# A change to a kernel

A Trainium2 kernel in raw Bass. Each change is traced through the code before it is run; then its result is given, and at the end why.

## The inputs

From the reference program:

~~~python
D_MODEL = 1024
BATCH = 1
SEQ = 256
DEPTH = 2
N_GROUPS = 4
GROUP_HEADS = 4
GROUP_WIDTH = D_MODEL // N_GROUPS
HEAD_DIM = GROUP_WIDTH // GROUP_HEADS
MIX_WIDTH = N_GROUPS * GROUP_WIDTH
CONV_WIDTH = 3
RWKV_DECAY_RANK = 64
RWKV_ICLR_RANK = 64
RWKV_GATE_RANK = 128
RWKV_GN_EPS = 64e-5
RET_CHUNK = 128
MLA_Q_RANK = 384
MLA_KV_RANK = 128
MLA_NOPE = 64
MLA_ROPE = 32
MLA_V = 64
ATTN_BLOCK = 128
D_FF = 2816
ROPE_BASE = 10000.0
NORM_EPS = 1e-6
MAX_POS_OFFSET = 4096
IN_SPLITS = (
    GROUP_WIDTH, GROUP_WIDTH, GROUP_WIDTH,
    GROUP_WIDTH, GROUP_WIDTH, GROUP_WIDTH,
    RWKV_DECAY_RANK, RWKV_DECAY_RANK,
    RWKV_ICLR_RANK, RWKV_ICLR_RANK,
    RWKV_GATE_RANK,
    GROUP_WIDTH, GROUP_WIDTH, GROUP_WIDTH, GROUP_WIDTH,
    MLA_Q_RANK, MLA_KV_RANK + MLA_ROPE,
)
IN_WIDTH = sum(IN_SPLITS)
N_MIXERS = 2
N_POOL_LAYERS = (DEPTH + 1) // 2
N_DN_LAYERS = DEPTH // 2
RMS_EPS = 1e-6
POOL_WINDOWS = (2, 4, 8, 16)
POOL_GROUPS = len(POOL_WINDOWS)
DN_CONV = 4
def setup_inputs(seed=0):
    out = dict(first_inputs(seed))
    for name, value in second_inputs(seed + 1).items():
        if name != "x":
            out[name + "_2"] = value
    return out
def setup_inputs(seed=0):
    import zlib
    import numpy as np
    out = dict(_drawn_inputs(seed))
    spreads = {}
    factors = {'rwkv_w2_f': 22.199,
     'rwkv_w2_b': 8.0,
     'rwkv_a2_b': 2.682,
     'rwkv_k_k': 87.629,
     'rwkv_lnx_b': 5.166,
     'ret_gn_g': 3.316,
     'mla_q_a_norm': 8.0,
     'mla_kv_a_norm': 4.969,
     'moe_router_b_2': 5.485,
     'rwkv_k_a': 2.718,
     'rwkv_lnx_g': 2.687}
    for name, (base, spread) in spreads.items():
        noise = np.random.default_rng([zlib.crc32(name.encode()), seed]).standard_normal(out[name].shape)
        drawn = base * np.exp(spread * noise) if base else spread * noise
        out[name] = __import__('jax').numpy.asarray(drawn.astype(out[name].dtype))
    for name, factor in factors.items():
        out[name] = (out[name] * factor).astype(out[name].dtype)
    return out
~~~

## The kernel

This version passes the check below. Parts that the changes do not touch are left out, as marked.

~~~python
from contextlib import ExitStack
import numpy as np
import concourse.bass as bass
from concourse import mybir
F32 = mybir.dt.float32
F32R = mybir.dt.float32r
BF16 = mybir.dt.bfloat16
I32 = mybir.dt.int32
U32 = mybir.dt.uint32
ALU = mybir.AluOpType
ACT = mybir.ActivationFunctionType
AX = mybir.AxisListType
# ... lines 13 to 18 left out
FF = 2816
EF = 3584
GW = 256
FG = FF // GW
EG = EF // GW
E = 8
IN_W = 3488
TILE = C * GW
RAW = 6
SPLIT = 3
# ... lines 29 to 69 left out
    for b in (1, 2, 4, 8, 16, 32):
        low.append((i[:, None] // (2 * b) == i[None, :] // (2 * b)) & ((i[:, None] // b) % 2 == 1)
                   & ((i[None, :] // b) % 2 == 0))
    j = np.arange(64)
    put("low64", np.tile(np.concatenate([m[:64, :64] for m in low], 1), (2, 1)))
    put("up64", np.tile(np.concatenate([m[:64, :64].T for m in low], 1), (2, 1)))
    put("strict_low64", np.tile(j[:, None] > j[None, :], (2, 1)))
    put("strict_up64", np.tile(j[:, None] < j[None, :], (2, 1)))
    put("incl_low64", np.tile(j[:, None] >= j[None, :], (2, 1)))
    put("incl_up64", np.tile(j[:, None] <= j[None, :], (2, 1)))
    put("incl_up", blk & (i[:, None] <= i[None, :]))
    r = np.zeros((P, P))
    for h in range(2):
        for j in range(32):
            r[h * 64 + 32 + j, h * 64 + j] = -1
            r[h * 64 + j, h * 64 + 32 + j] = 1
    put("rot64", r)
    r = np.zeros((96, 96))
    for j in range(16):
        r[64 + 16 + j, 64 + j] = -1
        r[64 + j, 64 + 16 + j] = 1
    put("rot96", r)
    put("reset", np.tile((np.arange(S) % 64 != 0)[None], (P, 1)))
    inv = np.zeros((P, 2), np.float32)
    inv[:, 0] = np.power(np.float32(10000.0), -(i % 32).astype(np.float32) / np.float32(32))
    inv[64:96, 1] = np.power(np.float32(10000.0), -((i[64:96] - 64) % 16).astype(np.float32) / np.float32(16))
    put("inv", inv)
    put("tri", i[:, None] < i[None, :])
    put("iota", np.tile(i[None], (P, 1)))
    sm = np.zeros((P, 16), np.float32)
    sm[:, SMALL["eps"]] = EPS
    sm[:, SMALL["gn_eps"]] = 64e-5
    sm[:, SMALL["half_pi"]] = np.pi / 2
    sm[:, SMALL["one"]] = 1.0
    put("small", sm)
    return c
def vectors(inputs):
    rows = [np.asarray(inputs[name])[l].reshape(n, P) for l in range(DEPTH) for name, n in LAYER_VECS]
    rows += [np.asarray(inputs[name]).reshape(n, P) for name, n in SECOND_VECS]
    return np.ascontiguousarray(np.concatenate(rows, 0).T)
def retention_decay():
    i = np.arange(S)
    g = np.log(1.0 - 2.0 ** (-5.0 - np.arange(4)))
    return np.exp(g[:, None, None] * np.abs(i[None, :, None] - i[None, None, :])).astype(np.float32)
BAND_W = S + P
def pool_bands():
    t = np.arange(S)
    bands = np.zeros((P, 4, BAND_W), np.float32)
    for g, width in enumerate((2, 4, 8, 16)):
        back = t[None, :] - t[:, None]
        m = np.where((back >= 0) & (back < width), 1.0 / np.minimum(t + 1, width)[None, :], 0.0) - np.eye(S)
        bands[:, g, 0:S] = m[0:P]
        bands[:, g, S:] = m[P:, P:]
# ... lines 123 to 129 stand in the diff
               "rk_std", "rk_kx", "rk_vps", "rk_ab", "rk_mLB", "rk_mtok", "rk_mMK", "rk_eLT", "rk_eLB", "rk_etok",
               "rk_eMK", "rk_X", "rk_Xsb", "rk_wu", "rk_wsb", "rk_usb", "rk_h", "rk_gp", "rk_gsb", "rk_s",
               "rk_ssb", "rk_prodd", "rk_bonus", "rk_y", "rk_dev", "rk_sqd", "rk_yn", "rk_yT"]
SOLVE_FLAGS = ["sol_T0", "sol_T1", "sol_TT0", "sol_TT1", "sol_y0", "sol_y1", "sol_ysb0", "sol_ysb1", "sol_z0", "sol_z1"]
SECOND_FLAGS = ["pooled", "pool_u0", "pool_u", "pool_m", "pool_hi", "pool_w", "pool_r", "x_final", "narrow_in", "narrow_hi", "narrow_lo", "narrow_sum", "narrow_row", "narrow_done", "dn_z0", "dn_z", "dn_sp", "dn_tap", "dn_gc", "dn_eg",
                "dn_tail", "dn_conv", "dn_silu", "dn_sq", "dn_ss", "dn_rt", "dn_gr", "dn_unit", "dn_turned",
                "dn_taken", "dn_diag", "dn_spread", "dn_gram", "dn_L", "dn_Lt", "dn_LTs", "dn_qks", "dn_qkt", "dn_qkTs",
                "dn_dec", "dn_exp", "dn_w", "dn_u", "dn_ws", "dn_us", "dn_a", "dn_as", "dn_r", "dn_rs", "dn_s",
                "dn_o", "dn_sqd", "dn_on", "dn_oT", "dn_om", "dn_om2", "dn_or", "dn_hi", "sel", "ranks", "top", "top_exp", "picked", "pick_turned", "gathered", "gather_hi",
                "bank_read", "y_made", "y_taken", "back"]
WORK = 10368
LAYER_PLAN = ['ffn1', 'mix_in', 'rwkv', 'out', 'ffn2']
APART = ("rwkv", "dn_in", "dn_core")
SECOND_PLAN = ['pool', 'ffn3', 'dn_in', 'dn_core', 'dn_out', 'route', 'moe', 'final2']
def build(nc, a, out):
    with ExitStack() as ctx:
        def sb(name, shape, dt=F32):
            return ctx.enter_context(nc.sbuf_tensor(name, shape, dt))
        def sem(name):
            return ctx.enter_context(nc.semaphore(name))
        con = sb("con", [P, NCONST])
        x = sb("x", [P, TT, D])
        vec = sb("vec", [P, DEPTH * NLV + NSV])
        raw = sb("raw", [P, RAW, TILE])
        whi = sb("whi", [P, SPLIT, TILE], F32R)
        wlo = sb("wlo", [P, SPLIT, TILE], F32R)
        xboth = sb("xboth", [P, C, 2, S], F32R)
        xhi, xlo = xboth[:, :, 0, :], xboth[:, :, 1, :]
        hhi = sb("hhi", [P, 2, 2, S], F32R)
        hlo = sb("hlo", [P, 2, 2, S], F32R)
        work = sb("work", [P, WORK])
        U = sb("U", [P, 32, S])
        rope = sb("rope", [P, 4, S])
        pos = sb("pos", [P, S], I32)
        turn = sb("turn", [P, TT, P])
        nar_row = sb("nar_row", [16, S])
        tiny = sb("tiny", [P, 128])
        dn_tiny = sb("dn_tiny", [P, 288])
        dn_rows = sb("dn_rows", [P, 16])
        nar = sb("nar", [P, C * 16])
        nar_hi = sb("nar_hi", [P, C * 16], F32R)
        nar_lo = sb("nar_lo", [P, C * 16], F32R)
        ids = sb("ids", [1, 16], I32)
        idx_u = sb("idx_u", [P, TT, E], U32)
        zero = sb("zero", [P, HALF], BF16)
        ps = ctx.enter_context(nc.psum_tensor("ps", [P, 8, HALF], F32))
        def const(name, lo=0, n=None, p=P):
            s, w = CONST[name]
            return con[0:p, s + lo:s + lo + (w if n is None else n)]
        def small(name, p=P):
            return const("small", SMALL[name], 1, p)
        sil = work[:, 0:2 * 512].rearrange("p (a b) -> p a b", a=2)
        hid = work[:, 1024:1536]
        xs = work[:, 1536:1536 + TT * D].rearrange("p (t d) -> p t d", t=TT)
        raw_landed = [sem(f"raw_landed{i}") for i in range(RAW)]
        raw_free = [sem(f"raw_free{i}") for i in range(RAW)]
        hi_ready = [sem(f"hi_ready{i}") for i in range(RAW)]
        far_landed = [sem(f"far_landed{i}") for i in range(FAR)]
        far_free = [sem(f"far_free{i}") for i in range(FAR)]
        split_ready = [sem(f"split_ready{i}") for i in range(SPLIT)]
# ... lines 190 to 203 left out
        staged = [sem(f"stage{i}") for i in range(max(len(LAYER_FLAGS), len(SECOND_FLAGS)))]
        for names in (LAYER_FLAGS, SECOND_FLAGS):
# ... lines 206 to 211 left out
        def take(eng, s, n=1):
            eng.wait_ge(s, n)
            eng.sem_clear(s)
# ... lines 215 to 222 left out
        def raw_slot(n):
            return raw[:, n % RAW, :], raw_landed[n % RAW], raw_free[n % RAW]
# ... lines 225 to 229 left out
        def load_apart(sp, n, src):
            take(sp, raw_free[n % RAW])
            dst = raw[:, n % RAW, :].rearrange("p (c a f) -> p c a f", c=C, a=2)
            for i in range(2):
                sp.dma_start(dst[:, :, i, :], src[:, :, 3 * i * P:(3 * i + 1) * P]).then_inc(raw_landed[n % RAW], 16)
        def cols(w, row0, col0, width=GW, blocks=C):
            return w[bass.ds(row0, blocks * P), bass.ds(col0, width)].rearrange("(c p) f -> p c f", p=P)
        def split_hi(act, n, width=TILE, landed=16, slot_of=raw_slot):
# ... lines 238 to 240 left out
            act.copy(whi[:, n % SPLIT, 0:width], buf[:, 0:width]).then_inc(hi_ready[n % RAW], 1)
        def split_lo(dve, n, width=TILE, slot_of=raw_slot):
            buf, _, free_ = slot_of(n)
            dve.tensor_tensor(wlo[:, n % SPLIT, 0:width], buf[:, 0:width], whi[:, n % SPLIT, 0:width],
                              ALU.subtract).then_inc(split_ready[n % SPLIT], 1)
# ... lines 246 to 304 left out
        def norm_vector(dve, gain, first):
            scale_vector(dve)
            for c in range(C):
# ... lines 308 to 310 left out
                dve.scalar_tensor_tensor(out=xlo[:, c, :], in0=turned_x(c, first), scalar=gain(c), in1=xhi[:, c, :],
                                         op0=ALU.mult, op1=ALU.subtract).then_inc(f["xt_ready"], 1)
# ... lines 313 to 345 left out
        def enter_vector(dve, gain, splits=None):
            for c in range(C):
# ... lines 348 to 352 left out
                dve.scalar_tensor_tensor(out=xlo[:, c, :], in0=turned_x(c, FFN_BANK), scalar=gain(c), in1=xhi[:, c, :],
                                         op0=ALU.mult, op1=ALU.subtract).then_inc(f["xt_ready"], 1)
# ... lines 355 to 423 left out
        def refill_vector(dve, n):
            take(dve, hi_ready[(n - 1 + SPLIT) % RAW])
            split_lo(dve, n - 1 + SPLIT)
        PASSES = ((whi, 0), (wlo, 0), (whi, 1))
        def take_split(pe, n):
            take(pe, split_ready[n % SPLIT])
        def wide_fresh(pe, n, first_bank):
            take_split(pe, n)
            wait_xt(pe, 0)
            for c in range(C):
                for b in range(2):
# ... lines 435 to 437 left out
                    pe.matmul(ps[:, first_bank + b, :], whi[:, n % SPLIT, at], xboth[:, c].rearrange("p a t -> p (a t)"),
                              start=(c == 0), stop=False, skip_group_check=True)
                    mm = pe.matmul(ps[:, first_bank + b, 0:S], wlo[:, n % SPLIT, at], xhi[:, c, :], start=False,
                                   stop=(c == C - 1), skip_group_check=True)
            return mm
        def wide(pe, n, first_bank):
            take_split(pe, n)
            for b in range(2):
                for c in range(C):
                    pe.matmul(ps[:, first_bank + b, :], whi[:, n % SPLIT, c * GW + b * P:c * GW + (b + 1) * P],
                              xboth[:, c].rearrange("p a t -> p (a t)"), start=(c == 0), stop=False, skip_group_check=True)
                for c in range(C):
                    mm = pe.matmul(ps[:, first_bank + b, 0:S], wlo[:, n % SPLIT, c * GW + b * P:c * GW + (b + 1) * P],
# ... lines 451 to 525 left out
        def ffn_vector(dve, n, groups):
            def add_hi(dst, first_bank):
                return dve.tensor_tensor(two(dst), two_parts(first_bank)[0], two(dst), ALU.add)
            def refill(m):
                take(dve, hi_ready[m % RAW])
# ... lines 531 to 541 left out
            def make_hidden(q):
# ... lines 543 to 546 left out
                dve.tensor_tensor(hlo[:, q], two(hid), hhi[:, q], ALU.subtract).then_inc(hid_ready[q], 1)
# ... lines 548 to 587 left out
        def start_vector(dve):
            for i in range(RAW):
                dve.sem_inc(raw_free[i], 1)
# ... lines 591 to 600 left out
        def first_splits_vector(dve):
            for i in range(SPLIT - 1):
                take(dve, hi_ready[i])
# ... lines 604 to 623 left out
        def rope_tables_pool(pool):
# ... lines 625 to 630 left out
            for k, shift in ((COS64, 0.25), (SIN64, 0.0), (COS96, 0.25), (SIN96, 0.0)):
# ... lines 632 to 638 left out
                pool.tensor_scalar(turns, turns, magic, None, ALU.subtract)
# ... lines 640 to 656 left out
        IN_TILES = -(-IN_W // GW)
# ... lines 658 to 691 left out
        def project_vector(dve, n, total, dst, rows=lambda j: slice(0, P), width=lambda j: TILE, ahead=lambda j: None):
            for j in range(-(-total // GW)):
                ahead(j)
                m = n + j
                take(dve, hi_ready[(m + SPLIT) % RAW])
                dve.tensor_copy(dst[rows(j), 2 * j + 1, :], ps[rows(j), 2 * (m % SPLIT) + 1, 0:S])
                split_lo(dve, m + SPLIT, width(j + SPLIT))
        def add_out(part, name, row0=lambda l: l * D, early=lambda act: None, mean_ahead=False, begin=lambda dve: None):
# ... lines 700 to 714 left out
            def vector(dve, n, l):
                begin(dve)
                for j in range(tiles - 1):
                    refill_vector(dve, n + j + 1)
# ... lines 719 to 722 left out
        def in_starts(j):
            return ((0, P), (P, P)) if j < IN_TILES - 1 else ((0, P), (64, 96))
        V_TILE, APART_TILE = 10, 9
        def in_width(p):
            return C * tile_width(IN_ORDER[p], IN_W) if p < IN_TILES else TILE
        def in_landed(p):
            return 32 if p < IN_TILES and IN_ORDER[p] == APART_TILE else 16
# ... lines 730 to 732 left out
        ret_sq = ret_tmp[:, 2:4, :]
        ret_rt = ret_tmp[:, 0:2, :]
        ret_g = U[:, U_RG:U_RG + 4:3, :]
        QD = 96
        mla_sq = work[:, 0:1024].rearrange("p (b t) -> p b t", b=4)
# ... lines 738 to 753 left out
        def put_part(dve, i, src):
            dve.tensor_copy(hhi[:, i], src)
            dve.drain()
            dve.tensor_tensor(hlo[:, i], src, hhi[:, i], ALU.subtract)
# ... lines 758 to 776 left out
        def mix_in_stream(sp, n, l):
# ... lines 778 to 784 left out
            return n + IN_TILES
        def mla_sums_tensor(pe):
            pe.wait_ge(f["mla_sq"], 1)
            for c in range(3):
                pe.matmul(half_of(3, 0), const("ones"), mla_sq[:, c, :], start=(c == 0), stop=(c == 2))
            pe.matmul(half_of(3, 1), const("ones"), mla_sq[:, 3, :], start=True, stop=True).then_inc(f["mla_ms"], 1)
        def mla_project_tensor(pe):
            pe.wait_ge(f["mla_w"], 32)
# ... lines 793 to 803 left out
        def mla_rot_tensor(pe):
            pe.wait_ge(f["qk_copied"], 1)
            pe.wait_ge(f["k_copied"], 1)
# ... lines 807 to 810 left out
        def ret_rot_tensor(pe):
            pe.wait_ge(f["in_act"], 6)
            pe.wait_ge(f["in_dve"], 5)
            for i in range(4):
                mm = pe.matmul(half_of(6 + i // 2, i % 2), const("rot64"), U[:, U_RQ + i, :], start=True, stop=True)
            mm.then_inc(f["rot"], 1)
        def mla_scores_tensor(pe):
            pe.wait_ge(f["mla_roped"], 1)
            for h in range(4):
                if h == 3:
                    pe.wait_ge(f["roped"], 1)
# ... lines 822 to 825 left out
        def ret_scores_tensor(pe):
            pe.wait_ge(f["roped"], 2)
            for h in range(4):
# ... lines 829 to 834 left out
                mm.then_inc(f["ret_scores"], 1)
        def ret_out_tensor(pe):
            for h in range(4):
                pe.wait_ge(f["ret_decayed"], h + 1)
# ... lines 839 to 841 left out
                if h % 2:
                    mm.then_inc(f["ret_o"], 1)
        def ret_sums_tensor(pe):
            pe.wait_ge(f["ret_sq"], 1)
            pe.wait_ge(f["mla_exp"], 4)
            for b in range(2):
                mm = pe.matmul(half_of(6, b), const("bdones"), ret_sq[:, b, :], start=True, stop=True)
            mm.then_inc(f["ret_ms"], 1)
        def mla_turn_tensor(pe):
            for h in range(4):
                pe.wait_ge(f["probs_normed"], h + 1)
                if h == 3:
                    pe.wait_ge(f["ret_rt"], 1)
# ... lines 855 to 867 left out
        def mix_in_tensor(pe, n, l):
# ... lines 869 to 890 left out
            return n + IN_TILES
        def mix_in_loads(act, l):
            act.dma_start(decay, a["decay"].rearrange("h (t p) i -> p h t i", p=P)).then_inc(f["decay_in"], 16)
            act.dma_start(mla_qb, flat2(a["mla_q_b"])[bass.ds(l * 384, 384), :]
                          .rearrange("(c p) n -> p c n", p=P)).then_inc(f["mla_w"], 16)
            act.dma_start(mla_kvb, flat2(a["mla_kv_b"])[bass.ds(l * P, P), :]).then_inc(f["mla_w"], 16)
        def mix_in_scalar(act, n, l):
# ... lines 898 to 902 left out
            for p, j in enumerate(IN_ORDER):
                if p == 3:
                    act.wait_ge(f["in_dve"], 2)
                    act.wait_ge(f["in_act"], 3)
                    act.activation(mla_sq, U[:, U_QA:U_QA + 4, :], ACT.Square).then_inc(f["mla_sq"], 1)
# ... lines 908 to 914 left out
                elif p == 6:
                    act.wait_ge(f["qkv"], 1)
                    act.copy(K[0:64, :, :], halves_of(5, 2, slice(0, 64))).then_inc(f["k_copied"], 1)
                elif p == 8:
                    act.wait_ge(f["in_dve"], 7)
                    act.activation(ret_g, ret_g, ACT.Silu).then_inc(f["ret_gated"], 1)
# ... lines 921 to 928 left out
                elif p == 11:
                    act.wait_ge(f["ret_o"], 2)
                    act.activation(ret_sq, halves_of(7, 1), ACT.Square).then_inc(f["ret_sq"], 1)
                    act.wait_ge(f["ret_ms"], 1)
                    act.activation(ret_rt, halves_of(6, 1), ACT.Sqrt, bias=small("eps"), scale=1.0 / 64) \
                       .then_inc(f["ret_rt"], 1)
# ... lines 935 to 939 left out
                elif p == 13:
                    act.wait_ge(f["rk_kk2"], 1)
                    act.activation(by_pair(rk_Kt[0]).rearrange("p b t -> p (b t)"), ps[:, 2, :], ACT.Sqrt).then_inc(f["rk_knorm"], 1)
                    act.wait_ge(f["in_act"], 12)
# ... lines 944 to 947 left out
                act.copy(U[:, 2 * j, :], half_of(m % SPLIT, 0)).then_inc(f["in_act"], 1)
                split_hi(act, m + SPLIT, in_width(p + SPLIT), in_landed(p + SPLIT))
            return n + IN_TILES
# ... lines 951 to 959 left out
        def mla_copy_vector(dve):
            dve.wait_ge(f["qkv"], 1)
            dve.wait_ge(f["in_dve"], 3)
# ... lines 963 to 980 left out
        def ret_rope_vector(dve):
            q = U[:, U_RQ:U_RQ + 4, :]
            dve.wait_ge(f["rot"], 1)
            dve.tensor_tensor(ret_tmp, halves_of(6, 2), bc(rope[:, SIN64, :], 4), ALU.mult).then_inc(f["roped"], 1)
            dve.tensor_tensor(q, q, bc(rope[:, COS64, :], 4), ALU.mult)
            dve.drain()
            dve.tensor_tensor(q, q, ret_tmp, ALU.add).then_inc(f["roped"], 1)
# ... lines 988 to 992 left out
        def ret_decay_vector(dve):
            dve.wait_ge(f["decay_in"], 16)
            for h in range(4):
                dve.wait_ge(f["ret_scores"], h + 1)
                dve.scalar_tensor_tensor(out=ret_s[:, h, :, :], in0=halves_of(RET_BANK[h], 1),
                                         scalar=64 ** -0.5, in1=decay[:, h, :, :], op0=ALU.mult,
                                         op1=ALU.mult).then_inc(f["ret_decayed"], 1)
# ... lines 1000 to 1008 left out
        def conv_vector(dve):
# ... lines 1010 to 1012 left out
            dve.wait_ge(f["in_act"], 10)
# ... lines 1014 to 1029 left out
        def ret_finish_vector(dve):
            o = ret_tmp[:, 2:4, :]
            dve.wait_ge(f["ret_rt"], 1)
            dve.wait_ge(f["ret_gated"], 1)
            dve.reciprocal(ret_rt, ret_rt)
            dve.drain()
            dve.tensor_tensor(ret_rt, ret_rt, ret_g, ALU.mult)
            dve.drain()
            for b in range(2):
                dve.scalar_tensor_tensor(out=o[:, b, :], in0=half_of(7, b), scalar=layer_vec("ret_gn_g")(b),
                                         in1=ret_rt[:, b, :], op0=ALU.mult, op1=ALU.mult)
            dve.drain()
            put_part(dve, 1, o)
            dve.drain().then_inc(f["ret_put"], 1)
        def mix_in_vector(dve, n, l):
            dve.wait_ge(consts_rest, 16)
            norm_vector(dve, layer_vec("mix_norm"), n % SPLIT)
            take(dve, hi_ready[(n - 1 + SPLIT) % RAW])
            split_lo(dve, n - 1 + SPLIT, in_width(SPLIT - 1))
            for p, j in enumerate(IN_ORDER):
# ... lines 1050 to 1070 left out
                rows = slice(0, P if j < IN_TILES - 1 else 96)
                take(dve, hi_ready[(m + SPLIT) % RAW])
                dve.tensor_copy(U[rows, 2 * j + 1, :], half_of(m % SPLIT, 1, rows)).then_inc(f["in_dve"], 1)
# ... lines 1074 to 1078 left out
            dve.tensor_tensor(xlo[:, 6:8, :], o, xhi[:, 6:8, :], ALU.subtract).then_inc(f["mla_put"], 1)
            return n + IN_TILES
# ... lines 1081 to 1186 left out
        def rk_scalar(act, n, l):
            act.wait_ge(f["ret_put"], 1)
# ... lines 1189 to 1228 left out
        def rk_build_tensor(pe, d):
# ... lines 1230 to 1234 left out
            else:
                pe.wait_ge(f["rk_vsb"], 1)
# ... lines 1237 to 1244 left out
            pe.wait_ge(f["part_added"], 2 * TT)
# ... lines 1246 to 1289 left out
        def rk_second_tensor(pe):
            pe.wait_ge(f["in_act"], 14)
            pe.wait_ge(f["in_dve"], 14)
# ... lines 1293 to 1300 left out
        def mix_out_tensor(pe, n, i):
            def opened(k):
                if i == 0 and k == 3:
                    rk_second_tensor(pe)
                    pe.wait_ge(f["mla_put"], 1)
            if i == 0:
                pe.wait_ge(f["ret_put"], 1)
            hp = ([[h[:, 0, b, :] for b in range(2)] for h in (hhi, hlo)], [[h[:, 1, b, :] for b in range(2)] for h in (hhi, hlo)],
                  [[h[:, 6 + b, :] for b in range(2)] for h in (xhi, xlo)])[i]
            down(pe, n + i, hp, TT, i == 2, OUT_BANKS, "part_y", i == 0, opened)
# ... lines 1311 to 1322 left out
        def rk_tensor(pe, n, l):
            pe.wait_ge(f["rk_w"], 80)
            pe.wait_ge(f["rk_tanh"], 1)
            pe.wait_ge(f["in_dve"], 13)
# ... lines 1327 to 1390 left out
        def rk_prep_vector(dve, d):
# ... lines 1392 to 1404 left out
            if d == 0:
                dve.tensor_tensor(exc, cum, sg, ALU.subtract)
                d_().then_inc(f["rk_cums"], 1)
            else:
                d_()
                dve.tensor_tensor(by_eight(ar[:, 0]), rk_tot[d].rearrange("p b c -> p (b c)").unsqueeze(2).to_broadcast([P, 8, CH]),
                                  by_eight(ar[:, 1]), ALU.subtract)
# ... lines 1412 to 1418 left out
                dve.tensor_copy(by_pair(rk_ksum), kd)
            else:
                dve.tensor_tensor(by_pair(rk_ksum), by_pair(rk_ksum), kd, ALU.add)
        def rk_scale_vector(dve, d):
            ar = rk_ar[d]
            dve.wait_ge(f["rk_exps"], d + 1)
            dve.tensor_tensor(by_pair(rk_B[d]), by_pair(rk_B[d]), by_pair(rk_ev[d]), ALU.mult)
            dve.scalar_tensor_tensor(out=by_eight(ar[:, 0]), in0=by_eight(rk_kk), scalar=-1.0, in1=by_eight(ar[:, 0]),
                                     op0=ALU.mult, op1=ALU.mult)
            dve.tensor_tensor(by_pair(ar[:, 1]), U[:, U_R:U_R + 2, :], by_pair(ar[:, 1]), ALU.mult)
            dve.tensor_tensor(by_pair(rk_K[d]), by_pair(rk_K[d]), by_pair(rk_ev[d]), ALU.mult).then_inc(f["rk_ab"], 1)
        def rk_evacuate_vector(dve, d):
            lo, up, strict, incl = MASKS[d]
            T, TT = by_eight(rk_T[d]), by_eight(rk_TT[d])
            dve.wait_ge(f["rk_mLB"], d + 1)
            dve.tensor_tensor(T, bank(0), mask64(lo), ALU.mult)
            dve.wait_ge(f["rk_eLT"], d + 1)
            dve.tensor_tensor(TT, banks_two(1, 0), mask64(up), ALU.mult)
            dve.tensor_tensor(by_eight(rk_btrb[d][:, 1]), banks_two(1, 1), mask64(incl), ALU.mult).then_inc(f["rk_eLB"], 1)
            dve.drain()
            dve.tensor_tensor(T, T, bc(eye64, 8), ALU.add).then_inc(f[f"sol_T{d}"], 1)
            dve.tensor_tensor(TT, TT, bc(eye64, 8), ALU.add).then_inc(f[f"sol_TT{d}"], 1)
            dve.wait_ge(f["rk_mMK"], d + 1)
            dve.tensor_tensor(by_eight(rk_MK[d]), banks_two(3, 0), mask64(strict), ALU.mult)
            dve.tensor_tensor(by_eight(rk_RK[d]), banks_two(3, 1), mask64(incl), ALU.mult).then_inc(f["rk_eMK"], 1)
        def rk_state_vector(dve, d, k):
            c = RANK[d][k]
            dve.wait_ge(f["rk_s"], 2 * (k - 1) + d + 1)
            for b in range(2):
                st = dve.scalar_tensor_tensor(out=rk_S[d][:, k - 1, b, :], in0=ps[:, H_BANK[d], (2 * (k - 1) + b) * 64:(2 * (k - 1) + b + 1) * 64],
                                              scalar=rk_tot[d][:, b, c:c + 1], in1=rk_H[d][:, b, c, :], op0=ALU.mult,
                                              op1=ALU.add)
            st.then_inc(f["rk_ssb"], 1)
        def part_add_vector(dve):
            for i, (t, s) in enumerate(PARTS):
                dve.wait_ge(f["part_y"], i + 1)
                dve.tensor_tensor(x_half(t, s), ps[:, OUT_BANKS[2 * t + s], :], x_half(t, s), ALU.add).then_inc(f["part_added"], 1)
        def rk_key_vector(dve):
            dve.wait_ge(f["in_act"], 11)
            dve.wait_ge(f["in_dve"], 11)
            for b in range(2):
                ka = layer_vec("rwkv_k_a")(b)
                dve.tensor_scalar(rk_omka[:, b:b + 1], ka, -1.0, 1.0, ALU.mult, ALU.add)
                dve.tensor_scalar(by_pair(rk_kk)[:, b, :], U[:, U_K + b, :], layer_vec("rwkv_k_k")(b), None, ALU.mult)
            dve.drain()
            dve.tensor_tensor(rk_ksum, rk_kk, rk_kk, ALU.mult).then_inc(f["rk_kx"], 1)
        def rk_unit_vector(dve):
            dve.wait_ge(f["rk_knorm"], 1)
            dve.tensor_scalar(rk_Kt[0], rk_Kt[0], 1e-12, None, ALU.max)
            dve.drain()
            dve.reciprocal(rk_Kt[0], rk_Kt[0])
            dve.drain()
            dve.tensor_tensor(rk_kk, rk_kk, rk_Kt[0], ALU.mult)
# ... lines 1472 to 1477 stand in the diff
            dve.tensor_copy(by_eight(rk_V), bank(0)).then_inc(f["rk_vsb"], 1)
            rk_prep_vector(dve, 1)
            rk_scale_vector(dve, 0)
# ... lines 1481 to 1487 stand in the diff
                dve.wait_ge(f["rk_wu"], d + 1)
                for k, dst in enumerate((rk_W, rk_U0)):
                    st = dve.tensor_copy(dst[d][:, 0], bank_two(WU_BANK[d], k))
                st.then_inc(f["rk_wsb"], 1)
            for b in range(2):
                st = dve.scalar_tensor_tensor(out=by_pair(rk_prod)[:, b, :], in0=U[:, U_R + b, :],
                                              scalar=layer_vec("rwkv_r_k")(b), in1=by_pair(rk_ksum)[:, b, :],
                                              op0=ALU.mult, op1=ALU.mult)
            st.then_inc(f["rk_prodd"], 1)
            for d in range(2):
                dve.wait_ge(f["rk_h"], d + 1)
                dve.tensor_tensor(by_eight(rk_H[d]), bank(H_BANK[d]),
                                  rk_tot[d].rearrange("p b c -> p (b c)").unsqueeze(2).to_broadcast([P, 8, CH]), ALU.mult)
                dve.wait_ge(f["rk_gp"], d + 1)
                dve.tensor_tensor(by_eight(rk_GT[d]), banks_two(GP_BANK[d], 0), bc(eye64, 8), ALU.add)
                dve.tensor_tensor(by_eight(rk_PT[d]), banks_two(GP_BANK[d], 1), by_eight(rk_ar[d][:, 1]),
                                  ALU.add).then_inc(f["rk_gsb"], 1)
            d_()
            for d in range(2):
                rk_state_vector(dve, d, 1)
            refill_vector(dve, n + 3)
            for d in range(2):
                rk_state_vector(dve, d, 2)
            rk_finish_vector(dve)
            return n + 3
        def rk_bonus_vector(dve):
            dve.wait_ge(f["rk_bonus"], 1)
            dve.tensor_tensor(by_pair(rk_ksum), ps[:, 2, :].rearrange("p (b t) -> p b t", b=2), U[:, U_V:U_V + 2, :], ALU.mult)
            dve.drain()
# ... lines 1517 to 1522 stand in the diff
            return n + 3
        def out_stream(sp, n, l):
            load_tile(sp, n, cols(w["w_out"], l * D + 2 * P, 0, D, 2))
            return n + 1
        def out_tensor(pe, n, l):
            down(pe, n, [[h[:, 2 + b, :] for b in range(2)] for h in (xhi, xlo)], TT, True, fresh=True)
            return n + 1
        def out_vector(dve, n, l):
            add_y(dve, 1.0)
            return n + 1
        def rk_finish_vector(dve):
            d_ = dve.drain
            yv, sq = by_eight(rk_yv), by_eight(rk_sq)
            dve.wait_ge(f["rk_y"], 1)
            dve.tensor_reduce(tiny[:, 40:48], bank(0), AX.X, ALU.add)
            d_()
            dve.scalar_tensor_tensor(out=yv, in0=tiny[:, 40:48].unsqueeze(2).to_broadcast([P, 8, 64]), scalar=-1.0 / 64,
                                     in1=bank(0), op0=ALU.mult, op1=ALU.add).then_inc(f["rk_dev"], 1)
            dve.wait_ge(f["rk_sqd"], 1)
            dve.tensor_reduce(tiny[:, 48:56], sq, AX.X, ALU.add).then_inc(f["rk_var"], 1)
            dve.wait_ge(f["rk_std"], 1)
            dve.reciprocal(tiny[:, 64:72], tiny[:, 56:64])
            d_()
            dve.tensor_tensor(yv, yv, tiny[:, 64:72].unsqueeze(2).to_broadcast([P, 8, 64]), ALU.mult) \
               .then_inc(f["rk_yn"], 1)
            rk_bonus_vector(dve)
            dve.wait_ge(f["rk_yT"], 1)
            o = by_pair(rk_kk)
            for b in range(2):
                dve.scalar_tensor_tensor(out=o[:, b, :], in0=ps[:, 1, b * S:(b + 1) * S], scalar=layer_vec("rwkv_lnx_g")(b),
                                         in1=by_pair(rk_ksum)[:, b, :], op0=ALU.mult, op1=ALU.add)
            d_()
            dve.tensor_tensor(o, o, ps[:, 3, :].rearrange("p (b t) -> p b t", b=2), ALU.mult)
            d_()
            dve.tensor_copy(xhi[:, 2:4, :], o)
            d_()
            dve.tensor_tensor(xlo[:, 2:4, :], o, xhi[:, 2:4, :], ALU.subtract)
        pool_u = work[:, 0:1024].rearrange("p (q t f) -> p q t f", q=2, t=TT)
        pool_band = work[:, 2048:2048 + 4 * BAND_W].rearrange("p (g t) -> p g t", g=4)
        pool_row = work[:, 5120:6144]
        pool_final = work[:, 8192:8192 + D]
        pool_gain = tiny[:, 80:80 + C]
        pool_r = tiny[:, 88:88 + TT]
        POOL_TILES = D // GW
        POOL_M_BANK = (1, 3, 4, 6)
        def pool_bank(p, t):
            return 4 + 2 * (p % 2) + t
        def pool_parts(g):
            return (hhi[:, g], hlo[:, g]) if g < 2 else (xhi[:, 2 * g - 4:2 * g - 2], xlo[:, 2 * g - 4:2 * g - 2])
        def pool_m(g):
            return halves_of(POOL_M_BANK[g], 1)
        def pool_stream(sp, n, l):
            project_stream(sp, n, w["pool_w_in_2"], 0, D)
# ... lines 1576 to 1662 left out
        def pool_vector(dve, n, l):
            def lo(g):
                hi, lo_ = pool_parts(g)
                dve.wait_ge(f["pool_hi"], g + 1)
                dve.tensor_tensor(lo_, pool_m(g), hi, ALU.subtract).then_inc(f["pooled"], 1)
# ... lines 1668 to 1680 left out
            refill_vector(dve, n)
# ... lines 1682 to 1686 left out
            for p in range(POOL_TILES):
# ... lines 1688 to 1691 left out
                if p == 0:
                    group_w = raw[:, (n + POOL_TILES) % RAW, :].rearrange("p (g b e) -> p g b e", g=4, b=2)
                    dve.wait_ge(raw_landed[(n + POOL_TILES) % RAW], 16)
                    dve.tensor_tensor(group_w, group_w, pool_row.rearrange("p (g e) -> p g e", g=4).unsqueeze(2)
                                      .to_broadcast([P, 4, 2, GW]), ALU.mult).then_inc(f["pool_w"], 1)
                if p < POOL_TILES - 1:
                    refill_vector(dve, m + 1)
# ... lines 1699 to 1704 left out
            refill_vector(dve, n + POOL_TILES)
# ... lines 1706 to 1753 left out
        def narrow_vector(dve, cols_n):
            dve.wait_ge(f["narrow_hi"], 1)
            dve.tensor_tensor(nar_lo[:, 0:C * cols_n], nar[:, 0:C * cols_n], nar_hi[:, 0:C * cols_n],
                              ALU.subtract).then_inc(f["narrow_lo"], 1)
# ... lines 1758 to 1897 left out
        def dn_in_vector(dve, n, l):
# ... lines 1899 to 1901 left out
            refill_vector(dve, n)
            for j in range(DN_TILES):
# ... lines 1904 to 1917 left out
                elif j == 10:
                    dve.wait_ge(f["dn_eg"], 1)
                    dve.tensor_tensor(dn_tail, ps[:, 6, 16:32].rearrange("p (t h) -> p t h", t=TT), dn_gc,
                                      ALU.subtract).then_inc(f["dn_tail"], 1)
# ... lines 1922 to 1925 left out
                elif j == 12:
# ... lines 1927 to 1938 left out
                    for t in range(TT):
                        dve.tensor_tensor(dn_dec[t], per_token(dn_gc, t, m=64), bank(6 + t), ALU.subtract)
                        dve.tensor_tensor(dn_decT[t], bank(6 + t), per_token(dn_gc, t, m=64), ALU.subtract)
# ... lines 1942 to 1967 left out
                take(dve, hi_ready[(m + SPLIT) % RAW])
# ... lines 1969 to 2129 left out
        def dn_core_vector(dve):
# ... lines 2131 to 2187 left out
            for t in range(TT):
                tk = slice(t * P, (t + 1) * P)
                for q in range(2):
                    dve.wait_ge(f["dn_hi"], 2 * t + q + 1)
                    dve.tensor_tensor(xlo[:, 4 * q:4 * q + 4, tk], dn_out[:, 4 * q:4 * q + 4, tk],
                                      xhi[:, 4 * q:4 * q + 4, tk], ALU.subtract)
# ... lines 2194 to 2235 left out
        RING = RAW + FAR
        def moe_slots(n):
            def slot_of(m):
                s = (m - n) % RING
                if s < RAW:
                    return raw_slot(n + s)
                return far[s - RAW], far_landed[s - RAW], far_free[s - RAW]
# ... lines 2243 to 2276 left out
        def route_vector(dve, n, l):
# ... lines 2278 to 2300 left out
            dve.tensor_tensor(wts[:, :, 1:2], tops[:, :, 1:2], tops[:, :, 0:1], ALU.subtract)
# ... lines 2302 to 2351 left out
            refill_vector(dve, n)
# ... lines 2353 to 2399 left out
        def moe_tensor(pe, n, l):
            first_tiles = range(n, n + SPLIT)
            def upper(m):
                if m not in first_tiles:
                    pe.wait_ge(hi_ready[m % RAW], 1)
                else:
                    take_split(pe, m)
            def lower(m):
                if m not in first_tiles:
                    take_split(pe, m)
                    pe.sem_clear(hi_ready[m % RAW])
            def by_token(m, dst, q, part_ready=lambda k: None):
                for k in range(2):
                    part_ready(k)
                    upper(m + k)
                    for c in range(C // 2):
                        for part in (xhi, xlo):
                            pe.matmul(dst, part[:, k * C // 2 + c, xhalf(q)], whi[:, (m + k) % SPLIT, c * EW:(c + 1) * EW],
                                      start=(k == 0 and c == 0 and part is xhi), stop=False)
                    lower(m + k)
                    for c in range(C // 2):
                        mm = pe.matmul(dst, xhi[:, k * C // 2 + c, xhalf(q)], wlo[:, (m + k) % SPLIT, c * EW:(c + 1) * EW],
# ... lines 2422 to 2432 left out
            def downs(m, g, final=False):
                take(pe, hid_ready[0])
                for k in range(2):
# ... lines 2436 to 2438 left out
                    for s in range(2):
                        for b in range(2):
                            for part in (hh, hl):
                                pe.matmul(ps[:, s, :], part[:, g % 2, 2 * k + b, :], whi[:, (m + k) % SPLIT, cols_of(b, s)],
                                          start=False, stop=False, skip_group_check=True)
                    lower(m + k)
                    for s in range(2):
                        for b in range(2):
                            mm = pe.matmul(ps[:, s, :], hh[:, g % 2, 2 * k + b, :], wlo[:, (m + k) % SPLIT, cols_of(b, s)],
# ... lines 2448 to 2585 left out
        def moe_vector(dve, n, l):
            slot_of = moe_slots(n)
            def refill(m, end):
                if m < end:
                    dve.wait_ge(hi_ready[m % RAW], 1)
# ... lines 2591 to 2593 left out
            def turned(g):
                take(dve, hid_hi)
                dve.tensor_tensor(hl[:, g % 2], ps[:, 2, :].rearrange("p (k t) -> p k t", t=P), hh[:, g % 2],
                                  ALU.subtract).then_inc(hid_ready[0], 1)
# ... lines 2598 to 2604 left out
            def gather_lo(bank, b, q):
                return dve.tensor_tensor(xlo[:, 4 * b:4 * b + 4, xhalf(q)], four(bank), xhi[:, 4 * b:4 * b + 4, xhalf(q)],
                                         ALU.subtract)
# ... lines 2608 to 2661 left out
            lo.then_inc(f["xt_ready"], 1)
            open_end = n + 10 * ITEM_TILES
            for k in range(4):
                refill(n + SPLIT + k, open_end)
            make_hid(0)
            n += 4
            pairs = dve.value_load(ids[0:1, 12:13], min_val=E // 2 - 1, max_val=SLOTS // 2 - 1)
            with long_loop(dve, pairs) as j:
                for q in range(2):
                    between(item(n + q * ITEM_TILES, q, j * 2 + q, open_end), q, open_end)
            end = n + 2 * ITEM_TILES - 4
            between(item(n, 0, pairs * 2, end), 0, end)
            item(n + ITEM_TILES, 1, pairs * 2 + 1, end, True)
            turned(2 * EN - 1)
            refill(end - 1, end)
            for i, (t, s) in enumerate(PARTS):
                dve.wait_ge(f["back"], i + 1)
                if i == len(PARTS) - 1:
                    dve.sem_clear(f["back"])
                    mean_vector(dve, 0)
                add_back(4 + 2 * t + s, t, s).then_inc(f["x_part"], 1)
            return n
        def flat2(w):
            return w.rearrange("l r c -> (l r) c")
        w = {k: flat2(a[k]) for k in ("ffn1_w_gate", "ffn1_w_up", "ffn1_w_down", "ffn2_w_gate", "ffn2_w_up",
                                      "ffn2_w_down", "w_in", "w_out", "ffn_w_gate_2", "ffn_w_up_2",
                                      "ffn_w_down_2", "pool_w_in_2", "dn_w_in_2", "dn_w_out_2")}
        STREAM, TENSOR, VECTOR, SCALAR, POOL = {}, {}, {}, {}, {}
        def add_ffn(part, gain, names, scale, in_layers, order=PARTS, mean_ahead=False):
            def is_first(n, l):
                return part == "ffn1" and l == 0
            def stream(sp, n, l):
                row = l * D if in_layers else 0
                frow = l * FF if in_layers else 0
                ffn_stream(sp, n, *(w[k] for k in names), row, frow, FG)
                return n + 3 * FG
            def tensor(pe, n, l):
                enter_tensor(pe, order)
                ffn_tensor(pe, n, FG)
                return n + 3 * FG
            def vector(dve, n, l):
                enter_vector(dve, gain, first_splits_vector if is_first(n, l) else None)
                factor_vector(dve, scale)
                ffn_vector(dve, n, FG)
                add_y(dve, None, lambda: refill_vector(dve, n + 3 * FG - 1), mean_ahead)
                return n + 3 * FG
            def scalar(act, n, l):
                enter_scalar(act, gain, order, first_splits_scalar if is_first(n, l) else None)
                refill_scalar(act, n)
                ffn_scalar(act, n, FG)
                return n + 3 * FG
            STREAM[part], TENSOR[part], VECTOR[part], SCALAR[part] = stream, tensor, vector, scalar
        add_ffn("ffn1", layer_vec("ffn1_norm"), ("ffn1_w_gate", "ffn1_w_up", "ffn1_w_down"), 0.5, True, mean_ahead=True)
        add_ffn("ffn2", layer_vec("ffn2_norm"), ("ffn2_w_gate", "ffn2_w_up", "ffn2_w_down"), 0.5, True)
# ... lines 2716 to 2721 stand in the diff
                squares_scalar(act, moe_scratch)
                return n
            def tensor(pe, n, l):
                return n
            def vector(dve, n, l):
                for t in range(TT):
                    rstd_vector(dve, t)
                take(dve, f["grow_in"], 16)
                for t in range(TT):
                    for s in range(2):
                        if then == "x_part" and (t, s) == PARTS[-1]:
                            mean_vector(dve, 0)
                        dve.scalar_tensor_tensor(out=x_half(t, s), in0=x_half(t, s), scalar=tiny[:, 6 + t:7 + t],
                                                 in1=grow[:, s * HALF:(s + 1) * HALF], op0=ALU.mult,
                                                 op1=ALU.mult).then_inc(f[then], 1)
                return n
            STREAM[part], TENSOR[part], VECTOR[part], SCALAR[part] = same, tensor, vector, scalar
        add_final("final2", "x_out")
        STREAM["mix_in"], TENSOR["mix_in"], VECTOR["mix_in"], SCALAR["mix_in"] = (mix_in_stream, mix_in_tensor, mix_in_vector,
                                                                                  mix_in_scalar)
        STREAM["rwkv"], TENSOR["rwkv"], VECTOR["rwkv"], SCALAR["rwkv"] = rk_out_stream, rk_tensor, rk_vector, rk_scalar
        STREAM["out"], TENSOR["out"], VECTOR["out"] = out_stream, out_tensor, out_vector
        SCALAR["out"] = lambda act, n, l: n + 1
        def add_mix(part, tensor, vector, scalar, pool=None):
            def wrap(fn):
                def go_on(eng, n, l):
                    if fn is not None:
                        fn(eng, l) if fn.__code__.co_argcount == 2 else fn(eng)
                    return n
                return go_on
            STREAM[part] = lambda sp, n, l: n
            TENSOR[part], VECTOR[part], SCALAR[part], POOL[part] = wrap(tensor), wrap(vector), wrap(scalar), wrap(pool)
        STREAM["pool"], TENSOR["pool"], VECTOR["pool"], SCALAR["pool"] = pool_stream, pool_tensor, pool_vector, pool_scalar
        STREAM["dn_in"], TENSOR["dn_in"], VECTOR["dn_in"], SCALAR["dn_in"] = (dn_in_stream, dn_in_tensor, dn_in_vector,
                                                                              dn_in_scalar)
        add_mix("dn_core", dn_core_tensor, dn_core_vector, dn_core_scalar)
        add_out("dn_out", "dn_w_out_2", lambda l: 0, route_loads, True, open_far)
        STREAM["route"] = lambda sp, n, l: n
        TENSOR["route"], VECTOR["route"], SCALAR["route"] = route_tensor, route_vector, route_scalar
        STREAM["moe"], TENSOR["moe"], VECTOR["moe"], SCALAR["moe"] = moe_stream, moe_tensor, moe_vector, moe_scalar
        block = ctx.enter_context(nc.Block())
        @block.sync
        def _(sp):
            start_sync(sp)
            n = 0
            for l in range(DEPTH):
                now["layer"] = l
                for part in LAYER_PLAN:
                    n = STREAM[part](sp, n, l)
            for part in SECOND_PLAN:
                n = STREAM[part](sp, n, None)
            for t in range(TT):
                sp.wait_ge(f["x_out"], 2 * t + 2)
                sp.dma_start(out.rearrange("o (t p) d -> p (o t) d", p=P)[:, t, :], x[:, t, :]).then_inc(f["x_in"], 16)
# ... lines 2776 to 2799 left out
        def _(pool):
            pool.wait_ge(consts_rest, 16)
            pool.wait_ge(f["pos_in"], 16)
            for l in range(DEPTH):
                for part in LAYER_PLAN:
                    POOL.get(part, lambda *a: None)(pool, 0, l)
# ... lines 2806 to 2835 left out
~~~

## The check

Each version is built for the chip and then run in the instruction-level simulator with its race detector on. The run must end, and the outputs must be finite and agree with the reference within bounds. A version can fail by a data race, a semaphore race, a deadlock, NaN or inf, wrong values, a read of memory that it has not written, or a refusal by the build. The simulator fills memory that was never written with NaN and refuses most reads of bytes that still belong to an earlier tile. The race detector takes semaphore waits and drains, with what follows from them, as order. Queue order serves between TensorE's matmuls and transposes, except in the row-tile case below; on another engine it does not order a compute instruction's write after an earlier compute instruction's read, whatever the distance. It also counts as data races, when nothing orders them, two engines on one PSUM bank and 32-partition quadrant, reads included; two matmuls from different row tiles of one tiling mode into one bank and quadrant; and two Pool instructions in which different Q7 cores both read or both write the same 16 partitions, the cores being counted from each operand's start partition. A wait on an engine's compute instruction covers its earlier compute instructions. Most reads of SBUF or PSUM bytes last written under another tensor's name are refused, padding included.

## Change 1, to the kernel above

~~~diff
--- before.py
+++ after.py
@@ -123,7 +123,7 @@
     return bands
 FLAGS = ["arrived", "consts", "x_in", "vecs", "x_part", "sq_part", "mean", "root", "y_part", "scaled", "transposed", "norm_hi", "row_made", "row_taken",
          "xt_ready", "pos_in", "angles", "decay_in", "grow_in", "x_out"]
-LAYER_FLAGS = ["in_act", "in_dve", "ret_put", "mla_put", "k_copied", "ret_gated", "rk_vsb", "part_y", "part_added", "rot", "roped", "ret_scores", "ret_decayed", "ret_o", "ret_sq", "ret_ms", "ret_rt", "mla_w", "mla_sq",
+LAYER_FLAGS = ["in_act", "in_dve", "ret_put", "mla_put", "k_copied", "ret_gated", "rk_vsb", "splits_over", "part_y", "part_added", "rot", "roped", "ret_scores", "ret_decayed", "ret_o", "ret_sq", "ret_ms", "ret_rt", "mla_w", "mla_sq",
                "mla_ms", "mla_rt", "mla_normed", "qkv", "qk_copied", "mla_rot", "mla_roped", "mla_scores", "mla_max",
                "mla_exp", "probs_normed", "probs_tr", "probs_t", "mla_o",
                "rk_w", "rk_tanh", "rk_logits", "rk_sig", "rk_kk2", "rk_knorm", "rk_cums", "rk_exps", "rk_var",
@@ -1472,6 +1472,7 @@
             dve.drain()
         def rk_vector(dve, n, l):
             d_ = dve.drain
+            dve.drain().then_inc(f["splits_over"], 1)
             dve.wait_ge(f["in_act"], 14)
             rk_prep_vector(dve, 0)
             dve.wait_ge(f["rk_vps"], 1)
@@ -1481,7 +1482,6 @@
             part_add_vector(dve)
             rk_scale_vector(dve, 1)
             for d in range(2):
-                refill_vector(dve, n + d + 1)
                 rk_evacuate_vector(dve, d)
             solve_vector(dve, eights(rk_T), eights(rk_TT), eights(rk_Y), (MASKS[0][0], MASKS[1][0]))
             for d in range(2):
@@ -1517,6 +1517,17 @@
             for b in range(2):
                 dve.tensor_scalar(by_pair(rk_ksum)[:, b, :], by_pair(rk_ksum)[:, b, :], layer_vec("rwkv_lnx_b")(b), None, ALU.add)
             dve.drain()
+        LAYER_TILES = 6 * FG + IN_TILES + 4
+        def rk_pool(pool, n, l):
+            pool.wait_ge(f["splits_over"], 1)
+            pool.drain()
+            n = l * LAYER_TILES + 3 * FG + IN_TILES
+            for d in range(2):
+                m = n + d + SPLIT
+                take(pool, hi_ready[m % RAW])
+                pool.tensor_tensor(wlo[:, m % SPLIT, :], raw[:, m % RAW, :], whi[:, m % SPLIT, :], ALU.subtract) \
+                    .then_inc(split_ready[m % SPLIT], 1)
+                pool.drain().then_inc(raw_free[m % RAW], 1)
         def rk_out_stream(sp, n, l):
             for i, j in enumerate((0, 2, 3)):
                 load_tile(sp, n + i, cols(w["w_out"], l * D + 2 * j * P, 0, D, 2))
@@ -2716,6 +2727,7 @@
         add_ffn("ffn3", second_vec("norm_ffn_g_2"), ("ffn_w_gate_2", "ffn_w_up_2", "ffn_w_down_2"), 1.0, False, BY_HALF, True)
         same = lambda eng, n, l: n
         POOL["ffn1"] = lambda pool, n, l: rope_tables_pool(pool)
+        POOL["rwkv"] = rk_pool
         def add_final(part, then):
             grow = final_row
             def scalar(act, n, l):
~~~

### Trace

1. The diff, hunk by hunk.
 - `LAYER_FLAGS` gains "splits_over"; later layer names move one place along the `staged` semaphores.
 - `rk_vector` opens with `dve.drain().then_inc(f["splits_over"], 1)`.
 - The loop before `rk_evacuate_vector` loses `refill_vector(dve, n + d + 1)`.
 - `LAYER_TILES` and `rk_pool` are new. `rk_pool` waits on splits_over, takes `hi_ready[m % RAW]`, subtracts into `wlo[:, m % SPLIT, :]`, and increments `split_ready` and `raw_free`.
 - `POOL["rwkv"] = rk_pool` is registered.

2. Semaphore count. LAYER_FLAGS has 19 + 9 + 5 + 9 + 10 + 10 + 8 = 70 names, and 71 after the change. SECOND_FLAGS also has 70. `range(max(...))` therefore makes 71 staged semaphores, one more than before. With 20 FLAGS and the rings the visible total is below the 256 on the core, of which some are reserved. The shift matters only if the unseen clears name semaphores by index; the visible code names them through `f`.

3. Do Pool's tile numbers match those that DVE gave up? FG = 11 and IN_TILES = ceil(3488/256) = 14. Tiles per layer are ffn1 33, mix_in 14, rwkv 3, out 1, ffn2 33, which sum to 84; `6 * FG + IN_TILES + 4` = 66 + 14 + 4 = 84. In layer 0 rwkv begins at n = 47, and in layer 1 at 131. The removed `refill_vector(dve, n + d + 1)` split tile n + d + 1 - 1 + 3, so 50 and 51. Pool computes `n + d + SPLIT`: 50 and 51, then 134 and 135. Raw slots are 2 and 3, split slots 2 and 0, in both layers. DVE's remaining `refill_vector(dve, n + 3)` does 52. No tile is skipped or done twice.

4. Can Pool's take of `hi_ready[2]` be met by an older tile? Tile 44 also uses index 2. The last trip of mix_in (p = 13, m = 46) takes tile 49, so DVE has taken and cleared 44, 45 and 46 by then. The drain that increments splits_over follows on DVE. Pool waits for it before its takes, so indices 2 and 3 hold only the increments for 50 and 51. That is what the flag is for.

5. Can DVE's later take of `hi_ready[2]`, for tile 56, be met by tile 50's increment? DVE takes 52, 53, 54 and 55 first. Tile 53 goes to whi slot 2, which PE must have finished reading for tile 50. PE reads it after `take_split`, which needs Pool's increment on `split_ready[2]`, which follows Pool's clear. Hence 53 being ready implies that Pool cleared index 2; likewise 54 implies index 3. The ACT wait before overwriting whi is in left-out lines, but overwriting whi without it would race already.

6. Operands and data edges. `raw` is F32 and `whi` and `wlo` are F32R, all in SBUF from partition 0 over 128 partitions. No PSUM is touched, so the Trainium skill's ban on GpSimd with PSUM does not apply. ACT's copy reads the landed raw tile and increments hi_ready, so Pool's read of raw and whi follows both the DMA and ACT. The full TILE width equals `refill_vector`'s default width, and the four-block load of w_out fills C * GW in the passing form.

7. The write into `wlo` slot 2: is PE finished with tile 47? DVE formerly ran `part_add_vector` first, whose `part_y` waits cover the PE matmuls for 47 to 49. Pool does not wait on part_y. It relies on hi_ready for 50, which ACT gives only after rewriting whi slot 2, also read by tile 47's matmuls. Whether ACT's unseen wait covers the last wlo matmul, too, turns on a line in `rk_scalar` that is left out. Semaphores count completed TensorE work in program order, so a wait on the end of the tile or on part_y would cover it.

8. `raw_free` and `split_ready`. Pool's drain before `raw_free` puts the subtract's reads before SP's reload. SP took the previous raw_free[2] before loading 50, so one increment is outstanding. PE cleared split_ready[2] for 47 before the chain that leads to Pool, and DVE's increment for 53 comes after PE took 50. Slots 3 and 0 repeat the pattern for 51.

9. Two Pool subtracts in a row: the second writes slot 0 after a drain, and the same cores serve the same partitions in both. Nothing overlaps without order.

10. The waits removed from DVE. The two hi_ready takes also ordered DVE after ACT up to `split_hi` of 50 and 51. `rk_evacuate_vector` still has its waits on rk_mLB, rk_eLT and rk_mMK, which cover its PSUM reads. `rk_scale_vector` just before it waits for rk_exps at d + 1 = 2, ordering ACT's exponentials. Whether rk_T, rk_TT or rk_MK alias bytes that ACT touches later is in the left-out layout; no printed line shows it.

11. Deadlock. Pool waits on DVE at the start of rwkv, then on ACT; PE waits on Pool for 50, in `out_tensor`. DVE waits on no Pool result before its own increment. No cycle appears.

12. Layer 1: can Pool's `wait_ge(f["splits_over"], 1)` be met by layer 0's increment? The printed wait does not clear the flag. Pool goes from `rk_pool` of layer 0 to `POOL["ffn1"]` of layer 1, `rope_tables_pool`, and then to the wait again. Layer flags such as in_act are awaited at the same counts in both layers, so something clears them; the clear, the use of "arrived" and the rest of Pool's loop are left out. The printed loop calls `rope_tables_pool` in each layer. If that call rewrites rope each time, `ret_rope_vector` of the previous layer must be behind it. The decisive line is not shown, so this stays the main doubt.

13. Weighing. Tile numbers, slots and operands close on printed code; hi_ready reuse and raw_free rest partly on left-out lines. The riskiest new access is Pool's write of wlo slots 2 and 0, held by `take(pool, hi_ready[m % RAW])`. If the layer boundary did not hold Pool, a race would follow; a lost ACT-to-DVE or PE-to-Pool edge would be a data race. Neither is shown by a printed line, and a pass is the likelier forecast.

Verdict before the run: it passes the check (chance of passing: 66 in 100).

### Result

The version passed the check. It also gave the right result on a Trainium2 chip.

## Why change 1 passed

A near version failed with a semaphore race:

~~~text
SemaphoreRace: Pool (I-18224) waits for semaphore $114 hi_ready2 >= 1 but is not ordered after DVE (I-12773) (cleared it to 0), which can make it false again after Activation (I-15713) (incremented it to 1) met it: on hardware the wait may pass before that, after it, or never.
~~~

From that version to this one:

~~~diff
--- before.py
+++ after.py
@@ -124,5 +124,5 @@
 FLAGS = ["arrived", "consts", "x_in", "vecs", "x_part", "sq_part", "mean", "root", "y_part", "scaled", "transposed", "norm_hi", "row_made", "row_taken",
          "xt_ready", "pos_in", "angles", "decay_in", "grow_in", "x_out"]
-LAYER_FLAGS = ["in_act", "in_dve", "ret_put", "mla_put", "k_copied", "ret_gated", "rk_vsb", "part_y", "part_added", "rot", "roped", "ret_scores", "ret_decayed", "ret_o", "ret_sq", "ret_ms", "ret_rt", "mla_w", "mla_sq",
+LAYER_FLAGS = ["in_act", "in_dve", "ret_put", "mla_put", "k_copied", "ret_gated", "rk_vsb", "splits_over", "part_y", "part_added", "rot", "roped", "ret_scores", "ret_decayed", "ret_o", "ret_sq", "ret_ms", "ret_rt", "mla_w", "mla_sq",
                "mla_ms", "mla_rt", "mla_normed", "qkv", "qk_copied", "mla_rot", "mla_roped", "mla_scores", "mla_max",
                "mla_exp", "probs_normed", "probs_tr", "probs_t", "mla_o",
@@ -1473,4 +1473,5 @@
         def rk_vector(dve, n, l):
             d_ = dve.drain
+            dve.drain().then_inc(f["splits_over"], 1)
             dve.wait_ge(f["in_act"], 14)
             rk_prep_vector(dve, 0)
@@ -1519,4 +1520,6 @@
         LAYER_TILES = 6 * FG + IN_TILES + 4
         def rk_pool(pool, n, l):
+            pool.wait_ge(f["splits_over"], 1)
+            pool.drain()
             n = l * LAYER_TILES + 3 * FG + IN_TILES
             for d in range(2):
~~~

The easiest place to break was Pool's `take(pool, hi_ready[m % RAW])`. `hi_ready` has six entries, so in layer 0 tile 50 shares index 2 with tile 44 and earlier tiles whose increments DVE takes and clears. On Pool's queue alone, nothing keeps its wait from being met by such an older increment.

The near version lacked the flag, and its message says so: Pool's wait on hi_ready2 "is not ordered after DVE (I-12773) (cleared it to 0)", which can undo the Activation increment that met it. Which tiles those two instructions belong to is not printed; an earlier index-2 tile is likely.

Two lines close this: `dve.drain().then_inc(f["splits_over"], 1)`, which stands after the last mix_in take (tile 49) and before anything else in `rk_vector`, and `pool.wait_ge(f["splits_over"], 1)`. The drain's increment stands behind the clears for 44 and 45 in DVE's program order, and Pool waits for it, so the clears for 44 and 45 precede Pool's takes for 50 and 51. The following `pool.drain()` was added with them; no run separates its effect.

Later takes stay ordered as well: DVE takes 53 before 56, and 53 reuses whi slot 2, which PE leaves only after Pool's `split_ready` increment for 50, issued after Pool's clear. The ACT wait in that chain is left out.

The trace in hindsight. Step 4 decided it: it found the shared index and the flag that orders Pool after DVE's clears, the very hazard in the near version's message.

Two steps are false. Step 6 speaks of "the four-block load of w_out", but tile 50 is loaded in `out_stream` with `cols(w["w_out"], l * D + 2 * P, 0, D, 2)`, which takes two blocks of D columns; they still fill the tile, so the step's conclusion stands. Step 11 says "DVE waits on no Pool result before its own increment". By step 5, DVE's take of 53 lies behind Pool's work on 50, and that take precedes DVE's layer 1 increment. The dependence is on earlier Pool work, so there is still no cycle.

The counts 70 and 71, the 84 tiles per layer, and tiles 50, 51, 134 and 135 recount correctly.

Steps 5, 7, 10 and 12 rested partly on left-out lines. The simulator pass settles for the checker the wlo reuse, the aliasing doubt and the layer 1 wait on splits_over; the clear itself remains unseen.

To carry over. When the taker of a ring semaphore moves to another engine, check that its first wait is ordered after the former taker's clears of the same index, and that the former taker's next take of that index is ordered after the new clear.
